# A change to a kernel

A Trainium2 kernel in raw Bass. Each change is traced through the code before it is run; then its result is given, and at the end why.

## The inputs

From the reference program:

~~~python
D_MODEL = 1024
BATCH = 1
SEQ = 256
DEPTH = 2
N_EVEN = (DEPTH + 1) // 2
N_ODD = DEPTH // 2
EPS = 1e-6
ATTN_WIDTH = D_MODEL // 2
CONV_WIDTH = D_MODEL // 2
DA_HEADS = 4
DA_HEAD_DIM = ATTN_WIDTH // (2 * DA_HEADS)
DA_V_DIM = 2 * DA_HEAD_DIM
Q_BLOCK = 128
CONV_KERNEL = 31
CONV_GROUPS = 8
AB_IN_WIDTH = 3 * ATTN_WIDTH + 2 * CONV_WIDTH
HGRN_HEADS = 8
HGRN_KDIM = D_MODEL // HGRN_HEADS
HGRN_VDIM = D_MODEL // HGRN_HEADS
HGRN_CHUNK = 32
HGRN_IN_WIDTH = 4 * D_MODEL
FFN_DENSE = 2816
N_EXPERTS = 8
TOP_K = 2
FFN_EXPERT = 3584
kernel_name = 'hybrid_diffattn_conformer_hgrn2_moe'
_drawn_inputs = setup_inputs
def setup_inputs(seed: int = 0) -> dict:
    key = jax.random.key(seed)
    ks = jax.random.split(key, 22)
    def normal(k, shape, scale):
        return jax.random.normal(k, shape, jnp.float32) * scale
    def gain(k, shape):
        return 1.0 + normal(k, shape, 0.02)
    return {
        'x': normal(ks[0], (BATCH, SEQ, D_MODEL), 1.0),
        'mix_norm': gain(ks[1], (DEPTH, D_MODEL)),
        'ffn_norm': gain(ks[2], (DEPTH, D_MODEL)),
        'ab_w_in': normal(ks[3], (N_EVEN, D_MODEL, AB_IN_WIDTH), D_MODEL ** -0.5),
        'ab_w_out': normal(ks[4], (N_EVEN, ATTN_WIDTH + CONV_WIDTH, D_MODEL), (ATTN_WIDTH + CONV_WIDTH) ** -0.5),
        'da_q_gain': gain(ks[5], (N_EVEN, DA_HEAD_DIM)),
        'da_k_gain': gain(ks[6], (N_EVEN, DA_HEAD_DIM)),
        'da_lambda': normal(ks[7], (N_EVEN, 4, DA_HEAD_DIM), 0.1),
        'da_subln': gain(ks[8], (N_EVEN, DA_V_DIM)),
        'conv_dw': normal(ks[9], (N_EVEN, CONV_KERNEL, CONV_WIDTH), CONV_KERNEL ** -0.5),
        'conv_dw_bias': normal(ks[10], (N_EVEN, CONV_WIDTH), 0.01),
        'conv_gn_gain': gain(ks[11], (N_EVEN, CONV_WIDTH)),
        'conv_gn_bias': normal(ks[12], (N_EVEN, CONV_WIDTH), 0.01),
        'hgrn_w_in': normal(ks[13], (N_ODD, D_MODEL, HGRN_IN_WIDTH), D_MODEL ** -0.5),
        'hgrn_lb_logits': normal(ks[14], (N_ODD, HGRN_HEADS * HGRN_KDIM), 0.5),
        'hgrn_norm': gain(ks[15], (N_ODD, D_MODEL)),
        'hgrn_w_out': normal(ks[16], (N_ODD, D_MODEL, D_MODEL), D_MODEL ** -0.5),
        'ffn_w_in': normal(ks[17], (N_EVEN, D_MODEL, 2 * FFN_DENSE), D_MODEL ** -0.5),
        'ffn_w_out': normal(ks[18], (N_EVEN, FFN_DENSE, D_MODEL), FFN_DENSE ** -0.5),
        'moe_router': normal(ks[19], (N_ODD, D_MODEL, N_EXPERTS), D_MODEL ** -0.5),
        'moe_w_in': normal(ks[20], (N_ODD, N_EXPERTS, D_MODEL, 2 * FFN_EXPERT), D_MODEL ** -0.5),
        'moe_w_out': normal(ks[21], (N_ODD, N_EXPERTS, FFN_EXPERT, D_MODEL), FFN_EXPERT ** -0.5),
    }
def setup_inputs(seed=0):
    import zlib
    import numpy as np
    out = dict(_drawn_inputs(seed))
    spreads = {}
    factors = {'da_k_gain': 9.224,
     'conv_dw_bias': 3.763,
     'conv_gn_gain': 13.393,
     'conv_gn_bias': 26.574,
     'hgrn_norm': 28.762,
     'da_subln': 6.353,
     'ffn_norm': 6.685}
    for name, (base, spread) in spreads.items():
        noise = np.random.default_rng([zlib.crc32(name.encode()), seed]).standard_normal(out[name].shape)
        drawn = base * np.exp(spread * noise) if base else spread * noise
        out[name] = __import__('jax').numpy.asarray(drawn.astype(out[name].dtype))
    for name, factor in factors.items():
        out[name] = (out[name] * factor).astype(out[name].dtype)
    return out
~~~

## The kernel

This version passes the check below. Parts that the changes do not touch are left out, as marked.

~~~python
import math
from contextlib import ExitStack
import concourse.bass as bass
from concourse import mybir
ALU = mybir.AluOpType
ACT = mybir.ActivationFunctionType
AX = mybir.AxisListType
F32 = mybir.dt.float32
F32R = mybir.dt.float32r
BF16 = mybir.dt.bfloat16
I8 = mybir.dt.int8
I32 = mybir.dt.int32
P = 128
T = 256
TT = T // P
D = 1024
KC = D // P
UC = 256
UNIT = KC * UC
OC = UNIT // D
R = 6
S = 3
# ... lines 23 to 27 left out
HH = 8
# ... lines 29 to 32 left out
U_AB_IN, N_AB_IN = 0, 10
U_AB_OUT, N_OUT = 10, 4
U_FFN = 14
FFN_STEPS = 11
U_HG_IN, N_HG_IN = U_FFN + 3 * FFN_STEPS, 16
U_HG_OUT = U_HG_IN + N_HG_IN
U_MOE = U_HG_OUT + N_OUT
# ... lines 40 to 45 left out
AB_ORDER = [1536, 2048, 1792, 2304, 0, 256, 512, 768, 1024, 1280]
HG_ORDER = [1024 + 256 * i for i in range(4)] + [256 * i for i in range(4)] \
    + [3072 + 256 * i for i in range(3)] + [2048 + 256 * i for i in range(4)] + [3072 + 256 * 3]
C_MIX, C_FFN, C_HN, C_LB, C_DWB, C_GG, C_GB, C_SUB, C_QG, C_KG = 0, 16, 32, 40, 48, 52, 56, 60, 61, 62
# ... lines 50 to 54 left out
GROUPS = PAIRS * (HH // 2) * TT
def build(nc, A, out):
    with ExitStack() as ctx:
        def sb(name, shape, dt=F32):
            return ctx.enter_context(nc.sbuf_tensor(name, shape, dt))
        def sem(name):
            return ctx.enter_context(nc.semaphore(name))
        bank = ctx.enter_context(nc.psum_tensor("bank", [P, 8, 512], F32))
# ... lines 63 to 68 left out
        h_h = sb("h_h", [P, KC, T], F32R)
        h_l = sb("h_l", [P, KC, T], F32R)
# ... lines 71 to 75 left out
        earlier = sb("earlier", [P, TT, NE, NE], I8)
# ... lines 77 to 80 left out
        eps = sb("eps", [P, 1])
# ... lines 82 to 86 left out
        warm = sb("warm", [P, 16])
        ident_h = sb("ident_h", [P, P], BF16)
        sb("spare", [P, 16])
        def phase(items):
            made = []
            with ExitStack() as inner:
                for n, shape, dt in items:
                    made.append(inner.enter_context(nc.sbuf_tensor(n, shape, dt)))
            return made
        (diag_b, ident_b, mask_b, conv_y, sig, q_raw, sq, rs, q_t, k_t, v_n,
         p_0, p_1, w_t, conv_in, lam, smx, nmx, ssum, rsum, par_rows, dw_rows, lam_rows, lam_prod) = phase([
            ("diag_b", [P, 2 * PE_TAPS - 16, P], F32), ("ident_b", [P, P], BF16), ("mask_b", [P, P], BF16),
            ("conv_y", [P, 4, T], F32),
            ("sig", [P, 512], F32), ("q_raw", [P, 4, 512], F32), ("sq", [P, 2, 512], F32), ("rs", [P, 2, 512], F32),
            ("q_t", [P, 2, HEADS, T], F32), ("k_t", [P, HEADS, T], F32), ("v_n", [P, TT, 512], F32),
            ("p_0", [P, 2, HEADS, P], F32), ("p_1", [P, 2, HEADS, T], F32), ("w_t", [P, HEADS, 384], F32),
            ("conv_in", [P, 4, TAPS - 1 + T], F32), ("lam", [P, 8], F32),
# ... lines 104 to 108 left out
        key_t, qry_t, val_n, lf_h, lf_l, att, dq, dk, decay, span, lmask, lb = phase([
            ("key_t", [P, HH, T], F32), ("qry_t", [P, HH, T], F32), ("val_n", [P, TT, D], F32),
            ("lf_h", [P, TT, D], F32R), ("lf_l", [P, TT, D], F32R), ("att", [P, HH, 3, P], F32),
            ("dq", [P, 2, 512], F32), ("dk", [P, 2, 512], F32), ("decay", [P, 2, 512], F32), ("span", [P, 5, 2, P], F32R),
            ("lmask", [P, 7, P], I8), ("lb", [P, 5, HH], F32)])
        (gain_row, x_g, x_b, sel, scat, hs_h, hs_l, m_silu, m_act, ma_h, ma_l, y_h, y_l,
         logit_t, logit, pick, above, chosen, rank, comb) = phase([
            ("gain_row", [P, D], F32), ("x_g", [P, TT, D], F32), ("x_b", [P, 3, TT, D], BF16),
            ("sel", [P, 2, TT, P], BF16), ("scat", [P, T], F32R),
            ("hs_h", [P, 2, KC, P], F32R), ("hs_l", [P, 2, KC, P], F32R), ("m_silu", [P, MC], F32), ("m_act", [P, MC], F32),
            ("ma_h", [P, 2, MC], F32R), ("ma_l", [P, 2, MC], F32R), ("y_h", [P, D], F32R), ("y_l", [P, D], F32R),
# ... lines 120 to 125 stand in the diff
        def qk_inv_of(i):
            return rs[:, i, :] if i < 2 else p_0[:, i - 2, :, :].rearrange("p h t -> p (h t)")
        gate_t = xn[:].rearrange("p a (b t) -> p (a b) t", t=T)
        def o_sqs(j):
            return key_t[:, 2 * j:2 * j + 2, :].rearrange("p a t -> p (a t)")
        def o_inv(j):
            return qry_t[:, 2 * j:2 * j + 2, :].rearrange("p a t -> p (a t)")
        def o_nrm(j):
            return (dq, dk)[j // 2][:, j % 2, :]
        log_f = att[:, :, 0:2, :].rearrange("p h a t -> p h (a t)")
        w_in = [sem(f"w_in{i}") for i in range(R)]
# ... lines 137 to 141 left out
        const, dve_const = sem("const"), sem("dve_const")
        n_sq, n_eps, n_rms, n_rs, n_xn, n_t, n_high, n_low = (
            sem(f"n_{k}") for k in "sq eps rms rs xn t high low".split())
# ... lines 145 to 152 left out
        hg_ev, hg_d, hg_ln, hg_t, hg_h, hg_l, hg_gg, hg_z = (sem(f"hg_{k}") for k in "ev d ln t h l gg z".split())
        hd, hd_cp, sp_d, sp_e, sp_m, sp_k, sp_s, sp_c0, sp_c1 = (sem(k) for k in "hd hd_cp sp_d sp_e sp_m sp_k sp_s sp_c0 sp_c1".split())
        o_o, o_sq, o_ms, o_ln, o_rs, o_n, o_g, o_h, o_l = (sem(f"o_{k}") for k in "o sq ms ln rs n g h l".split())
# ... lines 156 to 160 left out
        n_const = {}
# ... lines 162 to 165 left out
        ab_in, ab_out = in_cols(A["ab_w_in"][0]), out_rows(A["ab_w_out"][0])
        ffn_in, ffn_out = in_cols(A["ffn_w_in"][0]), out_rows(A["ffn_w_out"][0])
        hg_in, hg_out = in_cols(A["hgrn_w_in"][0]), out_rows(A["hgrn_w_out"][0])
        FFN_UP = FFN_STEPS * UC
        MOE_UP = MOE_STEPS * MC
        def as_in(t, slot):
# ... lines 172 to 202 left out
        def load(sp, u0, view, src, rounds=0):
            if u0 >= R:
                wait_split(sp, u0 - R, rounds)
            sp.dma_start(view(raw, u0 % R), src).then_inc(w_in[u0 % R], 16)
        def split_high(act, u0, rounds=0):
            act.wait_ge(w_in[u0 % R], 16 * (u0 // R + 1) + 16 * rounds)
            if u0 >= S:
                act.wait_ge(w_used, u0 - S + 1 + R * rounds)
            act.activation(w_h[:, u0 % S, :], raw[:, u0 % R, :], ACT.Copy).then_inc(w_high, 1)
        def split_low(eng, u0, rounds=0):
            eng.wait_ge(w_high, u0 + 1 + R * rounds)
            eng.tensor_tensor(w_l[:, u0 % S, :], raw[:, u0 % R, :], w_h[:, u0 % S, :],
                              ALU.subtract).then_inc(w_low, 1)
        block = ctx.enter_context(nc.Block())
        def param_rows(eng, done, *rows):
            for src, at in rows:
# ... lines 219 to 221 left out
        def _(pool):
            made = [0]
            def step(ins):
                made[0] += 1
                ins.then_inc(const, 1)
                pool.wait_ge(const, made[0])
            def select(view, pattern, base, cm, op=ALU.is_ge, fill=0.0):
                step(pool.affine_select(out=view, in_=view, compare_op=op, fill=fill, base=base, pattern=pattern,
                                        channel_multiplier=cm))
            step(pool.memset(ident[:], 0.0))
            select(ident[:], [[-1, P]], 0, 1, ALU.not_equal, 1.0)
# ... lines 233 to 238 stand in the diff
                pool.dma_start(router[:], A["moe_router"][0].rearrange("(c p) e -> p c e", p=P)).then_inc(rout_in, 16)
            step(pool.memset(ones_b[:], 1.0))
            step(pool.memset(mean_all[:], 1.0 / P))
            step(pool.memset(mean_64[:], 1.0 / HD))
            select(mean_64[:, 0:HD], [[0, HD]], HD - 1, -1)
            select(mean_64[:, HD:P], [[0, HD]], -HD, 1)
            step(pool.memset(ident_b[:], 0.0))
# ... lines 246 to 253 stand in the diff
            step(pool.memset(before_b[:], 1.0))
            select(before_b[:], [[1, P]], -1, -1)
            step(pool.memset(earlier[:], 1))
            select(earlier[:], [[0, TT], [1, NE], [-1, NE]], -1, 0)
            for r in range(2):
                step(pool.iota(slot_no[:, r, :], pattern=[[1, P]], base=CAP * r + 1, channel_multiplier=0,
                               allow_small_or_imprecise_dtypes=True))
                if CAP < P:
                    step(pool.memset(slot_no[:, r, CAP:P], -5.0))
            step(pool.iota(expert_no[:], pattern=[[-1, NE]], base=NE, channel_multiplier=0,
                           allow_small_or_imprecise_dtypes=True))
            n_const["early"] = made[0]
# ... lines 266 to 273 left out
            for n, h in enumerate(LEVELS):
                nb = P // (2 * h)
                for view in ([span[:, n // 2, n % 2, :]] if n < 6 else [span[:, 3, 0, :], span[:, 4, 0, :]]):
                    v = view.rearrange("p (b s r) -> p b s r", s=2, r=h)
                    select(v[:, :, 1, :], [[-2 * h, nb], [0, h]], -h, 1)
                    select(v[:, :, 1, :], [[2 * h, nb], [1, h]], h, -1)
                    select(v[:, :, 0, :], [[-2 * h, nb], [-1, h]], -1, 1)
                    select(v[:, :, 0, :], [[2 * h, nb], [0, h]], h - 1, -1)
                v = lmask[:, n, :].rearrange("p (b s r) -> p b s r", s=2, r=h)
                step(pool.memset(v[:, :, 1, :], 1))
                select(v[:, :, 1, :], [[-2 * h, nb], [0, h]], 0, 1)
                select(v[:, :, 1, :], [[2 * h, nb], [0, h]], h - 1, -1)
            select(span[:, 3, 1, :], [[-1, P]], -1, 1)
            select(span[:, 4, 1, :], [[1, P]], 0, -1)
            n_const["all"] = made[0]
            def gate_gain(heads):
                for h in heads:
                    pool.tensor_scalar(gate_t[:, h, :], gate_t[:, h, :], par[:, C_HN + h:C_HN + h + 1], None,
                                       ALU.mult).then_inc(hg_gg, 1)
            pool.wait_ge(hg_ev, 15)
            gate_gain(range(HH - 2))
# ... lines 295 to 304 left out
                        h = LEVELS[2 * p + li]
                        ins = pool.tensor_tensor(half_of(level_of(dk, g, li), h, 0), half_of(k, h, 0),
                                                 half_of(level_of(decay, g, li), h, 0), ALU.mult)
                    elif tt == 0:
                        ins = pool.tensor_tensor(level_of(dk, g, li), k, level_of(decay, g, li), ALU.mult)
                ins.then_inc(sp_k, 1)
            pool.wait_ge(hg_ev, 20)
            gate_gain((HH - 2, HH - 1))
            pool.wait_ge(o_ms, 4)
            pool.dma_start(gain_row[:], A["ffn_norm"][1:2, :].to_broadcast([P, D])).then_inc(gain_in, 16)
        @block.sync
# ... lines 316 to 326 stand in the diff
            def ffn_ab(u0, step, rounds=0):
                load(sp, u0, as_in, ffn_in[:, :, bass.ds(step * UC, UC)], rounds)
                load(sp, u0 + 1, as_in, ffn_in[:, :, bass.ds(step * UC + FFN_UP, UC)], rounds)
            ffn_ab(U_FFN, 0)
            ffn_ab(U_FFN + 2, 1)
            load(sp, U_FFN + 4, as_out, ffn_out[0])
            with sp.Fori(0, 4) as j:
                for k in (0, 1):
                    u0 = U_FFN + 5 + 3 * k
                    ffn_ab(u0, j * 2 + (2 + k), j)
                    load(sp, u0 + 2, as_out, ffn_out[j * 2 + (1 + k)], j)
            ffn_ab(U_FFN + 29, 10)
            load(sp, U_FFN + 31, as_out, ffn_out[9])
            load(sp, U_FFN + 32, as_out, ffn_out[10])
            for i in range(N_HG_IN):
                load(sp, U_HG_IN + i, as_in, hg_in[:, :, HG_ORDER[i]:HG_ORDER[i] + UC])
            for i in range(N_OUT):
                load(sp, U_HG_OUT + i, as_out, hg_out[i])
            w1, w2 = A["moe_w_in"][0], A["moe_w_out"][0]
            def moe_pair(u0, e, step, rounds):
                for up in range(2):
                    for half in range(2):
                        src = in_cols(w1[e])[:, half * KH:(half + 1) * KH, up * MOE_UP + step * MC:up * MOE_UP + (step + 1) * MC]
                        load(sp, u0 + 2 * up + half, as_half, src, rounds)
            def moe_rows(u0, e, step, rounds):
                for half in range(2):
                    load(sp, u0 + half, as_out, out_rows(w2[e])[2 * step + half], rounds)
# ... lines 354 to 358 left out
            def moe_round(r):
                moe_pair(U_MOE + r * MOE_UNITS, 0, 0, 0)
                moe_experts(r, moe_body, sp.Fori)
            moe_round(0)
            sp.wait_ge(r_flag, 1)
            over = sp.value_load(flag[0:1, 0:1], min_val=0, max_val=1)
            with sp.If(over > 0):
                moe_round(1)
            for half in range(2):
                for tt in range(TT):
                    v = slice(half * 512, (half + 1) * 512)
                    sp.wait_ge(m_add, over * (4 * NE) + (4 * NE - 3 + 2 * half + tt))
                    sp.dma_start(out[0, tt * P:(tt + 1) * P, v], x[:, tt, v]).then_inc(stored, 16)
            sp.wait_ge(stored, 16 * 4)
        @block.vector
        def _(dve):
            dve.memset(eps[:], EPS).then_inc(dve_const, 1)
# ... lines 376 to 385 left out
            def norm_scale(n, tt):
                dve.wait_ge(n_rms, TT * n + tt + 1)
                dve.reciprocal(n_stat[:, n, 4, tt:tt + 1], n_stat[:, n, 3, tt:tt + 1]).then_inc(n_rs, 1)
# ... lines 389 to 396 left out
            def token_rest(tt):
                dve.wait_ge(x_high, tt + 1)
                dve.tensor_tensor(x_g[:, tt, :], x_g[:, tt, :], x_b[:, 0, tt, :], ALU.subtract).then_inc(x_gain, 1)
            def token_low(tt):
                dve.wait_ge(x_mid, tt + 1)
                dve.tensor_tensor(x_b[:, 2, tt, :], x_g[:, tt, :], x_b[:, 1, tt, :], ALU.subtract).then_inc(x_low, 1)
# ... lines 403 to 415 left out
            def norm_low(n, col):
                for j in range(4):
                    dve.wait_ge(n_high, 8 * n + 2 * j + 2)
                    b = j if n == 3 else 4 + j
                    for c in range(2):
                        dve.scalar_tensor_tensor(out=h_l[:, 2 * j + c, :], in0=bank[:, b, c * T:(c + 1) * T],
                                                 scalar=par[:, col + 2 * j + c:col + 2 * j + c + 1], in1=h_h[:, 2 * j + c, :],
                                                 op0=ALU.mult, op1=ALU.subtract).then_inc(n_low, 1)
# ... lines 424 to 446 left out
            def conv_taps(i, first, end):
                if first == 0:
                    dve.wait_ge(c_g, i + 1)
                    for c in (2 * i, 2 * i + 1):
                        dve.tensor_scalar(conv_y[:, c, :], conv_in[:, c, 0:T], dw[:, c:c + 1], par[:, C_DWB + c:C_DWB + c + 1],
                                          ALU.mult, ALU.add).then_inc(c_y, 1)
                    first = 1
                with dve.Fori(first, end) as k:
                    for c in (0, 1):
                        ch = 2 * i + c
                        dve.wait_ge(c_y, k * 2 + (2 * TAPS * i + c - 1))
                        dve.scalar_tensor_tensor(out=conv_y[:, ch, :], in0=conv_in[:, ch, bass.ds(k, T)],
# ... lines 459 to 470 left out
            dve.wait_ge(const, n_const["early"])
            split_low(dve, 3)
            conv_value(0)
            for u in range(4, N_AB_IN + 1):
# ... lines 475 to 483 left out
            dve.tensor_tensor(lam[:, 4:5], lam[:, 3:4], lam[:, 2:3], ALU.subtract).then_inc(lam_d, 1)
            dve.wait_ge(lam_d, 4)
            dve.tensor_scalar(lam[:, 5:6], lam[:, 4:5], -LAM_INIT, None, ALU.add).then_inc(lam_d, 1)
            def row_max(b):
                n, w, idx = (4, P, 4 * b) if b < 2 else (2, T, 8 + 2 * (b - 2))
# ... lines 489 to 493 left out
            def weights(qt, pr):
                dve.wait_ge(s_ex, 8 * qt + 8)
                dve.reciprocal(rsum[:, 8 * qt:8 * qt + 8], ssum[:, 8 * qt:8 * qt + 8]).then_inc(s_rc, 1)
# ... lines 497 to 521 left out
            for b in range(2):
                dve.wait_ge(a_h, b + 1)
                dve.tensor_tensor(h_l[:, 2 * b:2 * b + 2, :], q_raw[:, b, :].rearrange("p (a t) -> p a t", a=2),
                                  h_h[:, 2 * b:2 * b + 2, :], ALU.subtract).then_inc(a_l, 1)
# ... lines 526 to 530 left out
            for b in range(2):
                dve.wait_ge(g_m, b + 1)
                v = conv_y[:, 2 * b:2 * b + 2, :]
                dve.tensor_tensor(v, v, bank[:, 2 + b, :].rearrange("p (a t) -> p a t", a=2), ALU.subtract).then_inc(g_c, 1)
# ... lines 535 to 539 left out
            for b in range(2):
                dve.wait_ge(g_h, b + 1)
                dve.tensor_tensor(h_l[:, 4 + 2 * b:6 + 2 * b, :], conv_y[:, 2 * b:2 * b + 2, :], h_h[:, 4 + 2 * b:6 + 2 * b, :],
                                  ALU.subtract).then_inc(g_l, 1)
            dve.wait_ge(r_high, 1)
            dve.tensor_tensor(router_l[:], router[:], router_h[:], ALU.subtract).then_inc(r_low, 1)
# ... lines 546 to 557 left out
            def ffn_low(s0, j2, par_s):
                dve.wait_ge(f_high, j2 + (s0 + 1))
                dve.tensor_tensor(act_l[:, par_s, :], act_f[:], act_h[:, par_s, :], ALU.subtract).then_inc(f_low, 1)
# ... lines 561 to 577 left out
            dve.tensor_tensor(lb[:, 0, :], par[:, C_LB:C_LB + HH], par[:, C_LB:C_LB + HH], ALU.subtract).then_inc(lb_d, 1)
            dve.wait_ge(lb_d, 2)
            dve.reciprocal(lb[:, 2, :], lb[:, 1, :]).then_inc(lb_d, 1)
# ... lines 581 to 583 left out
            dve.tensor_tensor(lb[:, 0, :], lb[:, 3, :], lb[:, 3, :], ALU.subtract).then_inc(lb_d, 1)
# ... lines 585 to 589 left out
            for i in range(N_HG_IN - 1):
                if i < 4:
                    dve.wait_ge(hg_ev, 2 * i + 2)
# ... lines 593 to 600 left out
                if i == 13:
                    for q in range(4):
# ... lines 603 to 605 left out
                        dve.tensor_tensor(lf_l[:, tt, v], bank[:, 2 + q, :], lf_h[:, tt, v], ALU.subtract).then_inc(hg_l, 1)
# ... lines 607 to 642 left out
            dve.wait_ge(const, n_const["all"])
# ... lines 644 to 648 left out
            own(3)
            dve.wait_ge(hd_cp, 4)
            for g in range(GROUPS):
                if 0 < g < GROUPS - 1:
                    decayed(g + 1)
                keep(g, 0)
                if g:
                    keep(g - 1, 1)
            keep(GROUPS - 1, 1)
            split_low(dve, U_HG_OUT + 1)
# ... lines 659 to 669 stand in the diff
                    hg_low(j - 1)
                if j == 3:
                    split_low(dve, U_HG_OUT + 2)
                    dve.wait_ge(hg_gg, HH)
                dve.wait_ge(o_n, j + 1)
                v = o_nrm(j).rearrange("p (a t) -> p a t", a=2)
                dve.tensor_tensor(v, v, gate_t[:, 2 * j:2 * j + 2, :], ALU.mult).then_inc(o_g, 1)
            hg_low(3)
            for u in range(U_HG_OUT, U_MOE - 2):
                split_low(dve, u + 3)
# ... lines 680 to 684 left out
            def step(ins):
                done[0] += 1
                ins.then_inc(r_d, 1)
                dve.wait_ge(r_d, done[0])
# ... lines 689 to 691 left out
            dve.tensor_copy(logit_t[:], bank[0:NE, 4, 0:T]).then_inc(r_lc, 1)
# ... lines 693 to 704 left out
            n_const["sel"] = done[0]
# ... lines 706 to 709 left out
            def gates():
# ... lines 711 to 716 left out
                step(dve.tensor_tensor(pick[:, 4, :], pick[:, 1, :], pick[:, 0, :], ALU.subtract))
                n_const["exp"] = done[0]
            def combine():
                dve.wait_ge(r_e, 1)
                step(dve.tensor_scalar(pick[:, 6, :], pick[:, 5, :], 1.0, None, ALU.add))
                step(dve.reciprocal(pick[:, 7, :], pick[:, 6, :]))
# ... lines 723 to 738 left out
            def gather_low(n, b):
                for i in range(2):
                    dve.wait_ge(m_hh, n * 2 + (i + 1))
                    dve.tensor_tensor(hs_l[:, b, 4 * i:4 * i + 4, :], bank[:, 5 + i, :].rearrange("p (c t) -> p c t", c=4),
                                      hs_h[:, b, 4 * i:4 * i + 4, :], ALU.subtract).then_inc(m_hl, 1)
# ... lines 744 to 746 left out
            def moe_low(s, b):
                dve.wait_ge(m_ah, s + 1)
                dve.tensor_tensor(ma_l[:, b, :], bank[:, 2, :], ma_h[:, b, :], ALU.subtract).then_inc(m_al, 1)
            def out_low(n, i):
                dve.wait_ge(m_yh, n * 2 + (i + 1))
                dve.tensor_tensor(y_l[:, i * 512:(i + 1) * 512], bank[:, 3 + i, :],
                                  y_h[:, i * 512:(i + 1) * 512], ALU.subtract).then_inc(m_yl, 1)
# ... lines 754 to 826 left out
        def _(act):
            act.wait_ge(const, n_const["rows"])
# ... lines 829 to 834 left out
            def table(func):
                act.activation(warm[:, tables[0]:tables[0] + 1], eps[:], func)
                tables[0] += 1
            def norm_sums(n):
                act.wait_ge(dve_const, 1)
                table(ACT.Sqrt)
                def rms(tt):
                    act.wait_ge(n_sq, 4 * n + 2 * tt + 2)
                    act.wait_ge(n_eps, TT * n + tt + 1)
                    act.activation(n_stat[:, n, 3, tt:tt + 1], n_stat[:, n, 1, tt:tt + 1], ACT.Sqrt, scale=1.0 / D,
                                   bias=n_stat[:, n, 2, tt:tt + 1]).then_inc(n_rms, 1)
# ... lines 846 to 855 left out
            def norm_high(n, col):
                if n == 0:
                    act.wait_ge(par_cp, 1)
                for j in range(4):
                    act.wait_ge(n_t, 4 * n + j + 1)
                    b = j if n == 3 else 4 + j
                    for c in range(2):
                        act.activation(h_h[:, 2 * j + c, :], bank[:, b, c * T:(c + 1) * T], ACT.Copy,
                                       scale=par[:, col + 2 * j + c:col + 2 * j + c + 1]).then_inc(n_high, 1)
            def inv_rms(n, count, src, dst, ready, ln, rs_sem, before=None):
                for i in range(n, n + count):
# ... lines 867 to 869 left out
                    act.activation(dst(i), src(i), ACT.Ln, bias=eps[:]).then_inc(ln, 1)
                for i in range(n, n + count):
                    act.wait_ge(ln, i + 1)
                    act.activation(dst(i), dst(i), ACT.Exp, scale=-0.5).then_inc(rs_sem, 1)
            norm_sums(0)
            split_high(act, 0)
            norm_high(0, C_MIX)
            table(ACT.Sigmoid)
            split_high(act, 1)
            split_high(act, 2)
            def values(u):
                act.activation(v_n[:, :, (u - 8) * UC:(u - 7) * UC], bank[:, AB_BANK[u], :].rearrange("p (a f) -> p a f", a=TT),
                               ACT.Copy).then_inc(v_cp, 1)
            for u in range(N_AB_IN):
# ... lines 884 to 888 left out
                if 4 <= u < 8:
# ... lines 890 to 892 left out
                    act.activation(q_raw[:, i, :], bank[:, AB_BANK[u], :], ACT.Copy).then_inc(qk_raw, 1)
# ... lines 894 to 896 left out
                split_high(act, u + 3)
                if u == 3:
                    table(ACT.Ln)
# ... lines 900 to 902 left out
            act.activation(lam[:, 2:4], lam[:, 0:2], ACT.Exp).then_inc(lam_e, 1)
            def numerators(b):
                act.wait_ge(s_nm, b + 1)
                n = 4 if b < 2 else 2
                for g in range(n):
                    idx = 4 * b + g if b < 2 else 8 + 2 * (b - 2) + g
                    c, h = (b, g) if b < 2 else ((b - 2) // 2, 2 * ((b - 2) % 2) + g)
                    w = P if b < 2 else T
                    dst = p_0[:, c, h, :] if b < 2 else p_1[:, c, h, :]
                    act.activation(dst, bank[:, 2 + b, g * w:(g + 1) * w], ACT.Exp, scale=HD ** -0.5,
                                   bias=nmx[:, idx:idx + 1], accum_out=ssum[:, idx:idx + 1]).then_inc(s_ex, 1)
            def scaled(qt, pr):
                act.wait_ge(s_rc, 2 * qt + 1)
                for h in range(HEADS):
                    act.activation(pr[:, 0, h, :], pr[:, 0, h, :], ACT.Copy,
                                   scale=rsum[:, 8 * qt + h:8 * qt + h + 1]).then_inc(s_p0, 1)
# ... lines 919 to 924 left out
            table(ACT.Ln)
            for h in range(HEADS):
                act.wait_ge(a_t, h + 1)
                act.activation(w_t[:, h, :], bank[:, 2 + h, 0:384], ACT.Copy).then_inc(a_wt, 1)
# ... lines 929 to 933 left out
            for b in range(2):
                act.wait_ge(a_of, b + 1)
                act.activation(h_h[:, 2 * b:2 * b + 2, :], q_raw[:, b, :].rearrange("p (a t) -> p a t", a=2), ACT.Copy).then_inc(a_h, 1)
            table(ACT.Ln)
# ... lines 938 to 942 left out
            table(ACT.Silu)
            for b in range(2):
                act.wait_ge(g_n, b + 1)
                for c in (2 * b, 2 * b + 1):
                    act.activation(conv_y[:, c, :], conv_y[:, c, :], ACT.Silu, scale=par[:, C_GG + c:C_GG + c + 1],
                                   bias=par[:, C_GB + c:C_GB + c + 1]).then_inc(g_s, 1)
                act.wait_ge(g_s, 2 * b + 2)
                act.activation(h_h[:, 4 + 2 * b:6 + 2 * b, :], conv_y[:, 2 * b:2 * b + 2, :], ACT.Copy).then_inc(g_h, 1)
            act.wait_ge(rout_in, 16)
            act.activation(router_h[:], router[:], ACT.Copy).then_inc(r_high, 1)
            for u in range(U_AB_OUT, U_FFN - 1):
                split_high(act, u + 3)
            norm_sums(1)
            norm_high(1, C_FFN)
            table(ACT.Silu)
            split_high(act, U_FFN + 2)
            def ffn_gate(s0, j2, s_par, a_used):
# ... lines 960 to 962 left out
                act.activation(silu_g[:], bank[:, s_par, :], ACT.Silu).then_inc(f_silu, 1)
            def ffn_high(s0, j2, s_par):
# ... lines 965 to 967 left out
                act.activation(act_h[:, s_par, :], act_f[:], ACT.Copy).then_inc(f_high, 1)
            ffn_gate(0, 0, 0, U_FFN + 1)
            split_high(act, U_FFN + 3)
            ffn_high(0, 0, 0)
            split_high(act, U_FFN + 4)
            split_high(act, U_FFN + 5)
            ffn_gate(1, 0, 1, U_FFN + 3)
            split_high(act, U_FFN + 6)
            ffn_high(1, 0, 1)
            split_high(act, U_FFN + 7)
            split_high(act, U_FFN + 8)
            with act.Fori(0, 4) as j:
                for k in (0, 1):
                    ffn_gate(2 + k, j * 2, k, U_FFN + 6 + 3 * k + j * 6)
                    split_high(act, U_FFN + 9 + 3 * k, j)
                    ffn_high(2 + k, j * 2, k)
                    split_high(act, U_FFN + 10 + 3 * k, j)
                    split_high(act, U_FFN + 11 + 3 * k, j)
            ffn_gate(10, 0, 0, U_FFN + 30)
            split_high(act, U_FFN + 33)
            ffn_high(10, 0, 0)
            split_high(act, U_FFN + 34)
            norm_sums(2)
            norm_high(2, C_MIX + 8)
            table(ACT.Sigmoid)
            split_high(act, U_HG_IN + 2)
            act.wait_ge(lb_d, 1)
            act.activation(lb[:, 1, :], lb[:, 0, :], ACT.Exp).then_inc(lb_d, 1)
            for i in range(N_HG_IN - 1):
                if i == N_HG_IN - 2:
                    table(ACT.Exp)
# ... lines 999 to 1001 left out
                if i < 4:
                    act.activation(log_f[:, c:c + 2, :], src, ACT.Sigmoid).then_inc(hg_ev, 1)
                    act.activation(key_t[:, c:c + 2, :], src, ACT.Sigmoid, scale=-1.0).then_inc(hg_ev, 1)
                elif i < 8:
                    act.activation(qry_t[:, c:c + 2, :], src, ACT.Silu).then_inc(hg_ev, 1)
                elif i < 11:
                    if i == 8:
                        act.wait_ge(n_t, 12)
                    act.activation(gate_t[:, c:c + 2, :], src, ACT.Silu).then_inc(hg_ev, 1)
                else:
                    act.activation(val_n[:, :, (i - 11) * UC:(i - 10) * UC], src, ACT.Copy).then_inc(hg_ev, 1)
                if i < N_HG_IN - 2:
                    split_high(act, U_HG_IN + i + 3)
                if i == 11:
                    for q in range(4):
                        act.wait_ge(hg_d, 3 * 4)
                        act.activation(log_f[:, 2 * q:2 * q + 2, :], log_f[:, 2 * q:2 * q + 2, :], ACT.Ln).then_inc(hg_ln, 1)
                if i == 13:
                    for q in range(4):
                        act.wait_ge(hg_t, q + 1)
                        tt, hq = q // 2, q % 2
                        act.activation(lf_h[:, tt, hq * 512:(hq + 1) * 512], bank[:, 2 + q, :], ACT.Copy).then_inc(hg_h, 1)
            for g in range(GROUPS):
                act.wait_ge(sp_d, g + 1)
                if g >= 2:
# ... lines 1027 to 1055 stand in the diff
            norm_high(3, C_FFN + 8)
            for tt in range(TT):
                act.wait_ge(x_gain, tt + 1)
                act.activation(x_b[:, 0, tt, :], x_g[:, tt, :], ACT.Copy).then_inc(x_high, 1)
            for tt in range(TT):
                act.wait_ge(x_gain, TT + tt + 1)
                act.activation(x_b[:, 1, tt, :], x_g[:, tt, :], ACT.Copy).then_inc(x_mid, 1)
            split_high(act, U_MOE + 2)
            table(ACT.Exp)
            def gather_high(n, b):
                for i in range(2):
                    act.wait_ge(m_gat, n * 2 + (i + 1))
                    act.activation(hs_h[:, b, 4 * i:4 * i + 4, :], bank[:, 5 + i, :].rearrange("p (c t) -> p c t", c=4), ACT.Copy).then_inc(m_hh, 1)
            def moe_gate(s, u0, rounds):
# ... lines 1070 to 1072 left out
                act.activation(m_silu[:], bank[:, 0, :], ACT.Silu).then_inc(m_si, 1)
            def moe_high(s, b):
                act.wait_ge(m_t, s + 1)
                act.activation(ma_h[:, b, :], bank[:, 2, :], ACT.Copy).then_inc(m_ah, 1)
            def out_high(n, i, used):
# ... lines 1078 to 1081 left out
                act.activation(y_h[:, i * 512:(i + 1) * 512], bank[:, 3 + i, :], ACT.Copy).then_inc(m_yh, 1)
            def moe_body(e, n, j, s, u0, rounds, hb, b, first, last):
# ... lines 1084 to 1089 left out
                if j == 4:
# ... lines 1091 to 1095 left out
                    act.activation(scat[:], bank[:, 7, 0:T], ACT.Copy).then_inc(m_scat, 1)
                split_high(act, u0 + 3, rounds)
                moe_high(s, b)
                split_high(act, u0 + 4, rounds)
                moe_gate(s + 1, u0 + 1, rounds)
                split_high(act, u0 + 5, rounds)
                split_high(act, u0 + 6, rounds)
                if final:
                    moe_high(s + 1, 1 - b)
                split_high(act, u0 + 7, rounds)
                if not final:
                    split_high(act, u0 + 8, rounds)
            def moe_round(r):
                u = U_MOE + r * MOE_UNITS
                n0, s0 = r * NE, r * NE * MOE_STEPS
                if r:
                    act.activation(m_silu[:, 0:1], eps[:], ACT.Silu)
                    for i in range(3):
                        split_high(act, u + i)
                gather_high(n0, 0)
                split_high(act, u + 3)
                if r == 0:
                    act.wait_ge(r_d, n_const["exp"])
                    act.activation(pick[:, 5, :], pick[:, 4, :], ACT.Exp).then_inc(r_e, 1)
                    table(ACT.Silu)
                split_high(act, u + 4)
                moe_gate(s0, u + 1, 0)
                split_high(act, u + 5)
                split_high(act, u + 6)
# ... lines 1125 to 1133 left out
        def _(pe):
# ... lines 1135 to 1138 left out
            def keep_warm(n, b):
                for _ in range(n):
                    pe.matmul(bank[:, b, :].rearrange("p (a t) -> p a t", a=4), ident_h[:],
                              ident_h[:].unsqueeze(1).to_broadcast([P, 4, P]), start=True, stop=True)
            def unit_to_features(u0, b, rounds=0, norm=None, midway=None):
                wait_split(pe, u0, rounds)
                wh, wl = as_in(w_h, u0 % S), as_in(w_l, u0 % S)
                for mch in range(2):
# ... lines 1147 to 1149 left out
                    for c in range(KC):
                        if norm is not None and mch == 0:
                            pe.wait_ge(n_low, KC * norm + c + 1)
                        last = three(bank[:, b, mch * T:(mch + 1) * T], wh[:, c, f], wl[:, c, f], h_h[:, c, :], h_l[:, c, :],
                                     c == 0, c == KC - 1)
                last.then_inc(w_used, 1)
            def unit_to_tokens(u0, b, midway=None):
                wait_split(pe, u0)
                wh, wl = as_in(w_h, u0 % S), as_in(w_l, u0 % S)
                for tt in range(TT):
# ... lines 1160 to 1162 left out
                    for c in range(KC):
                        last = three(bank[:, b, tt * UC:(tt + 1) * UC], h_h[:, c, t], h_l[:, c, t], wh[:, c, :], wl[:, c, :],
                                     c == 0, c == KC - 1)
                last.then_inc(w_used, 1)
            def unit_out(u0, ah, al, first, last_unit, rounds=0, midway=None):
                wait_split(pe, u0, rounds)
                wh, wl = as_out(w_h, u0 % S), as_out(w_l, u0 % S)
                def part(c, tt, half):
                    v = slice(half * 512, (half + 1) * 512)
                    return three(bank[:, 4 + 2 * tt + half, :], ah(c, tt), al(c, tt), wh[:, c, v], wl[:, c, v],
                                 first and c == 0, last_unit and c == OC - 1)
                if last_unit:
                    for tt in range(TT):
                        for half in range(2):
                            for c in range(OC):
                                last = part(c, tt, half)
                            if tt + half < 2:
                                last.then_inc(o_part, 1)
                else:
                    for c in range(OC):
                        if c == 1 and midway is not None:
                            midway()
                        for tt in range(TT):
                            for half in range(2):
                                last = part(c, tt, half)
                last.then_inc(w_used, 1)
            def norm_turn(n):
                if n:
                    keep_warm(3, 3)
                    pe.wait_ge(x_add, 4 * n)
                for tt in range(TT):
                    for j in range(4):
                        if j % 2 == 0:
                            pe.wait_ge(n_xn, 2 * (TT * n + tt) + j // 2 + 1)
                        b = j if n == 3 else 4 + j
                        for c in range(2):
                            last = pe.transpose(bank[:, b, c * T + tt * P:c * T + (tt + 1) * P],
                                                xn[:, tt, (2 * j + c) * P:(2 * j + c + 1) * P], ident[:])
                        if tt == TT - 1:
# ... lines 1202 to 1208 stand in the diff
            pe.transpose(bank[:, 0, 0:P], par_rows[:], ident[:]).then_inc(par_t, 1)
            pe.transpose(bank[:, 1, 0:P], dw_rows[:], ident[:]).then_inc(par_t, 1)
            pe.wait_ge(par_cp, 2)
            free = {4: (c_g, 1), 5: (c_s, 1), 6: (c_g, 2), 7: (c_s, 2), 8: (qk_sq, 1), 9: (qk_sq, 2)}
            def qk_mean(i):
                pe.wait_ge(qk_sq, i + 1)
                pe.matmul(bank[:, 4 + i, :], mean_64[:], sq[:, i % 2, :], start=True, stop=True).then_inc(qk_ms, 1)
            for u in range(N_AB_IN):
                if u in free:
                    pe.wait_ge(*free[u])
# ... lines 1219 to 1226 left out
            pe.wait_ge(const, n_const["early"])
            for b in range(6):
                qt = 0 if b < 2 else 1
                c = b if b < 2 else (b - 2) // 2
                n, w = (4, P) if qt == 0 else (2, T)
# ... lines 1232 to 1239 left out
            def conv_part(c, k0, k1):
                pe.wait_ge(c_diag, (c + 1) * PE_TAPS)
                for k in range(k0, k1):
                    first = TAPS - PE_TAPS + k
                    last = pe.matmul(bank[:, 0, c * T:(c + 1) * T], diag(c * PE_TAPS + k), conv_in[:, 2 + c, first:first + T],
# ... lines 1245 to 1254 left out
            for b in range(2):
                for h in (2 * b, 2 * b + 1):
                    pe.wait_ge(a_wt, h + 1)
                    o = (h % 2) * T
                    pe.matmul(bank[:, 6 + b, o:o + T], v_n[:, 0, h * P:(h + 1) * P], w_t[:, h, 0:T], start=True, stop=False,
                              skip_group_check=True)
                    last = pe.matmul(bank[:, 6 + b, o + P:o + T], v_n[:, 1, h * P:(h + 1) * P], w_t[:, h, T:T + P], start=False,
                                     stop=True, skip_group_check=True)
                last.then_inc(a_o, 1)
            def from_h(i):
                return (lambda c, tt: h_h[:, 2 * i + c, tt * P:(tt + 1) * P]), (lambda c, tt: h_l[:, 2 * i + c, tt * P:(tt + 1) * P])
            def ab_out_unit(i, midway=None):
                pe.wait_ge(*((a_l, i + 1) if i < 2 else (g_l, i - 1)))
                unit_out(U_AB_OUT + i, *from_h(i), i == 0, i == N_OUT - 1, midway=midway)
# ... lines 1269 to 1284 left out
            def ffn_out_unit(s0, j, b, first, last_unit, u0=None):
                pe.wait_ge(f_low, j * 2 + (s0 + 1))
                unit_out(U_FFN + 3 * s0 + 4 if u0 is None else u0, lambda c, tt: act_h[:, b, c * T + tt * P:c * T + (tt + 1) * P],
                         lambda c, tt: act_l[:, b, c * T + tt * P:c * T + (tt + 1) * P], first, last_unit, j)
# ... lines 1289 to 1306 left out
            for i in range(N_HG_IN - 1):
                if i >= 2:
                    pe.wait_ge(hg_ev, 2 * (i - 1) if i < 6 else i + 3)
# ... lines 1310 to 1320 left out
            def spans(g):
# ... lines 1322 to 1326 left out
                for a in range(2):
                    f = slice((2 * hp + a) * P, (2 * hp + a + 1) * P)
                    pe.matmul(bank[:, b, a * T:(a + 1) * T], lf_h[:, tt, f], mm, start=True, stop=False)
                    last = pe.matmul(bank[:, b, a * T:(a + 1) * T], lf_l[:, tt, f], mm, start=False, stop=True)
# ... lines 1331 to 1349 left out
            def head_outputs(j):
# ... lines 1351 to 1354 left out
                for h in (2 * j, 2 * j + 1):
                    o = (h % 2) * T
                    pe.matmul(bank[:, O_BANK[j], o:o + T], val_n[:, 0, h * P:(h + 1) * P], att[:, h, 0:2, :], start=True, stop=False,
                              skip_group_check=True)
                    last = pe.matmul(bank[:, O_BANK[j], o + P:o + T], val_n[:, 1, h * P:(h + 1) * P], att[:, h, 2, :], start=False,
                                     stop=True, skip_group_check=True)
                last.then_inc(o_o, 1)
            def head_means(j):
# ... lines 1363 to 1365 left out
                pe.matmul(bank[:, 2 + j, :], mean_all[:], o_sqs(j), start=True, stop=True).then_inc(o_ms, 1)
            pe.wait_ge(const, n_const["all"])
            pe.wait_ge(hg_ev, 18)
            pe.wait_ge(hg_l, 4)
            spans(0)
            pe.wait_ge(hg_ev, 19)
# ... lines 1372 to 1380 left out
                    spans(g + 2)
                scores(g)
                if g >= GROUPS - 5 and g % 2 == 1 and g < GROUPS - 1:
                    head_outputs((g - (GROUPS - 5)) // 2)
            head_outputs(2)
            for j in range(3):
                head_means(j)
            head_outputs(3)
            pe.wait_ge(o_ln, 1)
            unit_to_features(U_HG_OUT - 1, 2, midway=lambda: head_means(3))
            for i in range(N_OUT):
# ... lines 1392 to 1398 stand in the diff
                pe.wait_ge(n_low, KC * 3 + c + 1)
                three(bank[0:NE, 4, 0:T], router_h[:, c, :], router_l[:, c, :], h_h[:, c, :], h_l[:, c, :], c == 0, False)
                last = pe.matmul(bank[0:NE, 4, 0:T], router_l[:, c, :], h_l[:, c, :], start=False, stop=c == KC - 1,
                                 skip_group_check=True)
            last.then_inc(r_lt, 1)
            pe.wait_ge(r_lc, 1)
            for tt in range(TT):
                last = pe.transpose(bank[:, 5, tt * NE:(tt + 1) * NE], logit_t[:, tt * P:(tt + 1) * P], ident[0:NE, 0:NE])
            last.then_inc(r_lg, 1)
            keep_warm(8, 7)
            pe.wait_ge(r_d, n_const["sel"])
# ... lines 1410 to 1412 left out
            keep_warm(3, 7)
# ... lines 1414 to 1423 left out
            def gather_first():
                def rows(i, parts, first, final):
# ... lines 1426 to 1434 left out
                for i in range(2):
                    rows(i, (0, 1), True, False)
                pe.wait_ge(x_low, TT)
                for i in range(2):
                    rows(i, (2,), False, True).then_inc(m_gat, 1)
            def turn_selection(b):
                for tt in range(TT):
                    last = pe.matmul(bank[:, 7, tt * P:(tt + 1) * P], sel[:, b, tt, :], ident_h[:], start=True, stop=True)
# ... lines 1443 to 1538 left out
def kernel(**inputs):
# ... lines 1540 to 1548 left out
    out = nc.dram_tensor("out", (1, T, D), F32, kind="ExternalOutput").ap()
    build(nc, args, out)
    return run_bass_kernel_spmd(nc, [arrays], core_ids=[0]).results[0]["out"]
~~~

## The check

Each version is built for the chip and then run in the instruction-level simulator with its race detector on. The run must end, and the outputs must be finite and agree with the reference within bounds. A version can fail by a data race, a semaphore race, a deadlock, NaN or inf, wrong values, a read of memory that it has not written, or a refusal by the build. The simulator fills memory that was never written with NaN and refuses most reads of bytes that still belong to an earlier tile. The race detector takes semaphore waits and drains, with what follows from them, as order. Queue order serves between TensorE's matmuls and transposes, except in the row-tile case below; on another engine it does not order a compute instruction's write after an earlier compute instruction's read, whatever the distance. It also counts as data races, when nothing orders them, two engines on one PSUM bank and 32-partition quadrant, reads included; two matmuls from different row tiles of one tiling mode into one bank and quadrant; and two Pool instructions in which different Q7 cores both read or both write the same 16 partitions, the cores being counted from each operand's start partition. A wait on an engine's compute instruction covers its earlier compute instructions. Most reads of SBUF or PSUM bytes last written under another tensor's name are refused, padding included.

## Change 1, to the kernel above

~~~diff
--- before.py
+++ after.py
@@ -120,6 +120,7 @@
             ("logit_t", [NE, T], F32), ("logit", [P, 12, 2, NE], F32), ("pick", [P, 12, 2], F32),
             ("above", [P, 2, TT, NE, NE], F32), ("chosen", [P, 3, 64], BF16),
             ("rank", [P, TT * (NE + 1)], F32), ("comb", [P, TT * (NE + 1)], F32)])
+        out_h, out_l = (v[:].rearrange("p a d -> p (a d)").rearrange("p (c t) -> p c t", t=T) for v in (lf_h, lf_l))
         diag_a = xn[:].rearrange("p a (b t) -> p (a b) t", t=P)
         def diag(n):
             return diag_a[:, n, :] if n < 16 else diag_b[:, n - 16, :]
@@ -233,6 +234,9 @@
             step(pool.memset(par_rows[:], 0.0))
             step(pool.memset(dw_rows[:], 0.0))
             n_const["rows"] = made[0]
+            step(pool.memset(ident_h[:], 0.0))
+            select(ident_h[:], [[-1, P]], 0, 1, ALU.not_equal, 1.0)
+            n_const["warm"] = made[0]
             with nc.allow_non_contiguous_dma(reason="small parameters, loaded once"):
                 param_rows(pool, par_in_pool, (A["conv_dw_bias"], C_DWB), (A["conv_gn_gain"], C_GG), (A["conv_gn_bias"], C_GB))
                 pool.dma_start(lam_rows[:], A["da_lambda"].rearrange("o a b -> o (a b)").to_broadcast([P, 4 * HD])).then_inc(lam_in, 16)
@@ -246,8 +250,6 @@
             select(ident_b[:], [[-1, P]], 0, 1, ALU.not_equal, 1.0)
             step(pool.memset(mask_b[:], 0.0))
             select(mask_b[:], [[-1, P]], 0, 1, ALU.is_ge, NEG)
-            step(pool.memset(ident_h[:], 0.0))
-            select(ident_h[:], [[-1, P]], 0, 1, ALU.not_equal, 1.0)
             step(pool.memset(conv_in[:, :, 0:TAPS - 1], 0.0))
             step(pool.memset(q_t[HD:P, 0, :, :], 0.0))
             step(pool.memset(q_t[0:HD, 1, :, :], 0.0))
@@ -316,11 +318,12 @@
         def _(sp):
             for tt in range(TT):
                 sp.dma_start(x[:, tt, :], A["x"][0, tt * P:(tt + 1) * P, :]).then_inc(x_in, 16)
+            load(sp, U_AB_IN, as_in, ab_in[:, :, AB_ORDER[0]:AB_ORDER[0] + UC])
             sp.wait_ge(const, n_const["rows"])
             with nc.allow_non_contiguous_dma(reason="small parameters, loaded once"):
                 sp.dma_start(dw_rows[0:TAPS * 4, :], A["conv_dw"].rearrange("o k (c p) -> (o k c) p", p=P)).then_inc(par_in, 16)
                 param_rows(sp, par_in, (A["ffn_norm"], C_FFN), (A["hgrn_norm"], C_HN), (A["hgrn_lb_logits"], C_LB))
-            for i in range(N_AB_IN):
+            for i in range(1, N_AB_IN):
                 load(sp, U_AB_IN + i, as_in, ab_in[:, :, AB_ORDER[i]:AB_ORDER[i] + UC])
             for i in range(N_OUT):
                 load(sp, U_AB_OUT + i, as_out, ab_out[i])
@@ -659,11 +662,9 @@
             dve.wait_ge(hg_gg, HH - 2)
             def hg_low(j):
                 dve.wait_ge(o_h, j + 1)
-                dve.tensor_tensor(h_l[:, 2 * j:2 * j + 2, :], o_nrm(j).rearrange("p (a t) -> p a t", a=2),
-                                  h_h[:, 2 * j:2 * j + 2, :], ALU.subtract).then_inc(o_l, 1)
+                dve.tensor_tensor(out_l[:, 2 * j:2 * j + 2, :], o_nrm(j).rearrange("p (a t) -> p a t", a=2),
+                                  out_h[:, 2 * j:2 * j + 2, :], ALU.subtract).then_inc(o_l, 1)
             for j in range(4):
-                dve.wait_ge(o_ln, j + 1)
-                dve.reciprocal(o_inv(j), o_inv(j)).then_inc(o_rs, 1)
                 dve.wait_ge(o_rs, j + 1)
                 dve.tensor_tensor(o_nrm(j), bank[:, O_BANK[j], :], o_inv(j), ALU.mult).then_inc(o_n, 1)
                 if j >= 1:
@@ -1027,29 +1028,38 @@
                     act.wait_ge(sp_m, g - 1)
                     act.wait_ge(sp_k, g - 1)
                 act.activation(decay[:, g % 2, :], bank[:, (0, 1, 6)[g % 3], :], ACT.Exp).then_inc(sp_e, 1)
-            table(ACT.Sqrt)
+            table(ACT.Ln)
             def head_square(j):
                 act.wait_ge(o_o, j + 1)
                 act.activation(o_sqs(j), bank[:, O_BANK[j], :], ACT.Square).then_inc(o_sq, 1)
+            def head_log(j):
+                act.wait_ge(o_ms, j + 1)
+                act.activation(o_inv(j), bank[:, 2 + j, :], ACT.Ln, bias=eps[:]).then_inc(o_ln, 1)
             def head_root(j):
-                act.wait_ge(o_ms, j + 1)
-                act.activation(o_inv(j), bank[:, 2 + j, :], ACT.Sqrt, bias=eps[:]).then_inc(o_ln, 1)
+                act.wait_ge(o_ln, j + 1)
+                act.activation(o_inv(j), o_inv(j), ACT.Exp, scale=-0.5).then_inc(o_rs, 1)
+            def head_high(j):
+                act.wait_ge(o_g, j + 1)
+                act.activation(out_h[:, 2 * j:2 * j + 2, :], o_nrm(j).rearrange("p (a t) -> p a t", a=2), ACT.Copy).then_inc(o_h, 1)
             head_square(0)
             head_square(1)
             split_high(act, U_HG_OUT + 1)
             head_square(2)
             for j in range(3):
+                head_log(j)
+            for j in range(3):
                 head_root(j)
             head_square(3)
+            head_high(0)
+            head_log(3)
+            head_high(1)
             head_root(3)
             table(ACT.Silu)
+            head_high(2)
             act.wait_ge(w_used, U_HG_OUT)
-            for j in range(4):
-                if j == 3:
-                    act.activation(gate_t[:, HH - 2:HH, :], bank[:, 2, :].rearrange("p (a t) -> p a t", a=2), ACT.Silu).then_inc(hg_ev, 1)
-                    split_high(act, U_HG_OUT + 2)
-                act.wait_ge(o_g, j + 1)
-                act.activation(h_h[:, 2 * j:2 * j + 2, :], o_nrm(j).rearrange("p (a t) -> p a t", a=2), ACT.Copy).then_inc(o_h, 1)
+            act.activation(gate_t[:, HH - 2:HH, :], bank[:, 2, :].rearrange("p (a t) -> p a t", a=2), ACT.Silu).then_inc(hg_ev, 1)
+            split_high(act, U_HG_OUT + 2)
+            head_high(3)
             for u in range(U_HG_OUT, U_MOE - 1):
                 split_high(act, u + 3)
             norm_sums(3)
@@ -1202,7 +1212,8 @@
                             last.then_inc(n_t, 1)
                     if tt == 0:
                         keep_warm(WARM[n], 4 if n == 3 else 3)
-            pe.wait_ge(const, n_const["rows"])
+            pe.wait_ge(const, n_const["warm"])
+            keep_warm(16, 3)
             norm_turn(0)
             pe.wait_ge(par_in, 16 * 10)
             pe.wait_ge(par_in_pool, 16 * 3)
@@ -1392,7 +1403,8 @@
                 pe.wait_ge(o_l, i + 1)
                 if i == 0:
                     pe.wait_ge(o_n, 2)
-                unit_out(U_HG_OUT + i, *from_h(i), i == 0, i == N_OUT - 1)
+                unit_out(U_HG_OUT + i, lambda c, tt: out_h[:, 2 * i + c, tt * P:(tt + 1) * P],
+                         lambda c, tt: out_l[:, 2 * i + c, tt * P:(tt + 1) * P], i == 0, i == N_OUT - 1)
             norm_turn(3)
             pe.wait_ge(r_low, 1)
             for c in range(KC):
~~~

### Trace

1. The hunks in order.
 - Views `out_h`, `out_l` over `lf_h`, `lf_l`, shape [P, 8, 256].
 - Pool builds `ident_h` right after `n_const["rows"]` and records `n_const["warm"]`; the later build of it is deleted.
 - SP loads unit 0 before its wait on `const`; its loop starts at 1.
 - DVE: `hg_low` uses `out_h`/`out_l`; the wait on `o_ln` and the reciprocal that incremented `o_rs` go.
 - ACT: the root becomes Ln then Exp (`o_ln`, `o_rs`), and `head_high` is interleaved with `head_log` and `head_root`.
 - PE: waits for "warm", then runs `keep_warm(16, 3)` on bank 3.
 - PE: `unit_out` for the HGRN output takes `out_h`/`out_l`.

2. Views. Per partition `lf_h` holds 2 × 1024 = 2048 elements, and 8 × 256 = 2048. Both stay F32R, and the bytes are read under the name that wrote them. Features 2j and 2j+1 are written at [:, 2j:2j+2, :] and read at `out_h[:, 2 * i + c, tt * P:(tt + 1) * P]`. The highest index is 7. The shapes agree.

3. Pool. `ident_h` costs two `step` calls wherever it stands, so "early" and "all" keep their totals, and "warm" = "rows" + 2. `step` waits after each increment, so the select follows its memset. PE waits for "warm", which is at least "rows", before `keep_warm` reads `ident_h`. The matmuls write bank 3 with start=True from bf16 operands, as the helper does elsewhere, and later PE writes to the bank follow in queue order. The printed lines show no other engine on bank 3 during norm 0; lines 846-855 are left out. Nothing printed conflicts.

4. SP. For unit 0, `u0 >= R` is false (0 < 6), so no split wait is needed; the slot is `raw` 0 and `w_in[0]` gets 16. Units 1 to 9 follow in order, and unit 6 still waits for unit 0's split. The `par_in` count is not touched. Closed.

5. Semaphores of the inverse root. `head_log(j)` waits `o_ms >= j+1`, writes `o_inv(j)` and raises `o_ln`. `head_root(j)` waits `o_ln >= j+1`, rewrites it by Exp with scale -0.5 and raises `o_rs`. DVE waits `o_rs >= j+1`. Each semaphore has one incrementing engine, ACT. exp(-0.5 ln(ms + eps)) is the reciprocal root, so the value is right.

6. Can the new ACT order deadlock? ACT runs square 0, 1, the split, square 2, logs 0-2, roots 0-2, then square 3, which needs `o_o` 4 from `head_outputs(3)`. `head_high(0)` needs `o_g` 1: DVE j=0 has `o_rs` 1 and Pool's first six gate gains, so it arrives. `head_log(3)` needs `o_ms` 4 from PE's midway call, which needs square 3 (lines 1363-1365 are left out). `head_high(1)` needs `o_g` 2: DVE j=1 passes `hg_low(0)` on `o_h` 1. `head_root(3)` has `o_ln` 4. `head_high(2)` needs `o_g` 3, after `hg_low(1)` on `o_h` 2. The gate Silu waits only for `w_used`. `head_high(3)` needs DVE j=3, which needs `o_rs` 4, `o_h` 3, the split of U_HG_OUT+2 and `hg_gg` 8; all are raised earlier. No cycle shows.

7. Reuse of `lf_h` and `lf_l`. PE's `spans` reads them. `head_high(0)` follows `o_g` 1, thus `o_rs` 1, `o_ms` 1, and PE's means come after the last spans. `hg_low(0)` follows `o_h` 1. Both overwrites are ordered. `h_h` is still read by the last `unit_to_features` and is now left alone in this phase.

8. Banks of `unit_out`. It writes `bank[:, 4 + 2 * tt + half, :]`, banks 4, 5, 6, 7. The means go to `bank[:, 2 + j, :]`, so j=2 is bank 4 and j=3 is bank 5. Which wait of PE covers ACT's read of bank 5 in `head_log(3)`?
 - Before the change the first copy to `h_h`, which raised `o_h` 1, stood after `head_root(3)` in ACT's queue. The chain `o_h` 1, `hg_low(0)`, `o_l` 1 therefore covered the bank 5 read.
 - After the change ACT issues `head_high(0)`, then `head_log(3)`. `o_h` 1 belongs to an instruction before the read, so it covers logs 0-2 only.

9. The remaining PE waits before bank 5 is written. PE waits `o_ln >= 1` (covers bank 2), then runs `unit_to_features(U_HG_OUT - 1, 2, ...)` with `head_means(3)` midway, which writes bank 5 and raises `o_ms` 4. No wait inside or before `head_means(3)` can cover a read that itself waits for `o_ms` 4. Then comes i=0: `pe.wait_ge(o_l, 1)`, met by DVE in its j=1 pass after `o_h` 1. `pe.wait_ge(o_n, 2)` is met by DVE's j=1 multiply, which needs only `o_rs` 2, from `head_root(1)`, earlier than `head_log(3)`. `wait_split` for U_HG_OUT concerns a split that DVE does before `split_low(dve, U_HG_OUT + 1)`, ahead of this loop. None leads back to `o_ln` 4, `o_rs` 4 or `o_h` 2.

10. Consequence on bank 5. i=0 has first=True and is not the last unit, so c=0, tt=0, half=1 writes all of bank 5 with start set. ACT's Ln reads the same bank over all 128 partitions. In time ACT may often finish first, since half a unit of matmuls lies between, but no semaphore says so. The Trainium skill's PSUM page states that a TensorE write and a ScalarE read on one bank and quadrant at once collide, and asks for semaphore guards by bank and quadrant. Bank 4 is safe: `head_log(2)` precedes `head_high(0)`.

11. The other banks of `unit_out`. The wait on `o_n` 2 is unchanged, and `head_square(3)` still precedes `head_high(0)`, so `o_h` 1 covers the squares. The value of O_BANK is left out, but those waits lose nothing here.

12. Weighing. Deadlock, shapes, moved constants and the `lf` reuse hold on the printed lines. The bank 5 pair, ACT's `head_log(3)` read against PE's first `unit_out` write, has lost its only ordering chain, and that holds on every schedule the detector examines. The forecast is a data race on a PSUM bank.

Verdict before the run: it fails with a data race (chance of passing: 7 in 100).

### Result

The version failed with a data race.

~~~text
PsumBankConflict: PSUM bank conflict (core 0): PE WRITE(bank) and the earlier Activation READ(bank) both use PSUM bank 5, partitions 0-31, and nothing orders them: the earlier instruction is Activation instruction #289 and engine PE is only synchronized with Activation instructions through #288.
Prior Instruction I-6107 : ACT Activation wait:S[o_ms]>=4 out=[dt.float32@qry_t_set+1536:[[2048, 128], [1, 512]]] in=[dt.float32@bank_set+2560:[[4096, 128], [1, 512]], dt.float32@eps_set:[[1, 128], [1, 1]], 1, 0] func=ActivationFunctionType.Ln  update:S[o_ln]++1
Current Instruction I-11301 :  PE Matmult out=[dt.float32@bank_set+2560:[[4096, 128], [1, 512]]] in=[dt.float32r@w_h_set+512:[[6144, 128], [1, 512]], dt.float32r@lf_h_set:[[2048, 128], [1, 128]]] start_tensor_calc=True stop_tensor_calc=False tile_size=(128, 128) tile_position=(0, 0) 
~~~

## Trying a fix

Steps 8 to 10 found this: Activation #289 is `head_log(3)`, waiting `o_ms` 4 and reading bank 5 (2560 = 5 × 512); PE, synchronized through #288, writes it in `unit_out`. PE must wait for `o_ln` 4 there; this keeps the new ACT order.

~~~diff
--- before.py
+++ after.py
@@ -1404,4 +1404,5 @@
                 if i == 0:
                     pe.wait_ge(o_n, 2)
+                    pe.wait_ge(o_ln, 4)
                 unit_out(U_HG_OUT + i, lambda c, tt: out_h[:, 2 * i + c, tt * P:(tt + 1) * P],
                          lambda c, tt: out_l[:, 2 * i + c, tt * P:(tt + 1) * P], i == 0, i == N_OUT - 1)
~~~

`head_log(3)` raises `o_ln` to 4 on completing its read, so PE's first bank 5 write follows it. The wait adds no cycle: `head_means(3)` precedes it in PE's queue, and `head_high(0)` ahead of the log needs only `o_g` 1. No counts or storage change. A later fault over reused `lf_h` bytes or an unseen bank reader in the left-out lines remains possible, but the printed waits make it unlikely. Chance of passing: 90 in 100.

The patched version passed the check.

The run confirms the order on bank 5 for this check; it was not run on a chip. The patch cures the fault and keeps the whole change, giving up the overlap of PE's first `unit_out` matmuls, bank 4's included, with the Ln. "PE must wait for `o_ln` 4" is too strong: `o_rs` 4 would serve, as would `head_log(3)` ahead of `head_high(0)`.

## Why change 1 failed

Two engines must not use one PSUM bank and 32-partition quadrant at the same time, so a semaphore wait, or what follows from one, has to order the two, by the check and the Trainium skill's PSUM page. Before the change the position of the first copy, behind the root, gave that order. That page says the chip does not arbitrate; an overlap in time gives a `PSUM_COLLISION` error and mostly wrong data for the reader. Whether they would overlap was not run.

The trace in hindsight. Steps 8 and 9 decided it, and the message confirmed them. In step 5, "Each semaphore has one incrementing engine, ACT" fits `o_ln` and `o_rs`, but PE raises `o_ms`; the conclusion stands. Step 3 rested partly on left-out lines (846-855) and step 6 on 1363-1365; step 11 leaves O_BANK unknown. The pass of the patched version, which adds only the `o_ln` wait, shows that in the simulator none of these, nor the `lf_h` reuse of step 7, hides a second failure.

To carry over. When an engine's instructions are reordered so that a signalling instruction moves ahead of a PSUM access, recheck which later accesses of other engines to that bank and quadrant relied on that signal to cover it.
